# A change to a kernel

A Trainium2 kernel in Tile for eight cores. Each change is traced through the code before it is run; then its result is given, and at the end why.

## The inputs

From the reference program:

~~~python
D_MODEL = 2048
BATCH = 1
SEQ = 256
DEPTH = 1
D_MIX = D_MODEL
HEAD_DIM = 128
N_Q_HEADS = 8
N_KV_HEADS = 2
GROUP = N_Q_HEADS // N_KV_HEADS
ATTN_W = N_Q_HEADS * HEAD_DIM
LRU_W = D_MIX - ATTN_W
LRU_BLOCKS = 8
LRU_BW = LRU_W // LRU_BLOCKS
LRU_C = 8.0
CONV_W = 4
CONV_LEFT = 2
D_FF = 5632
PLE_DIM = 256
GRID_W = 64
ROPE_THETA = 10000.0
AXIS_DIM = HEAD_DIM // 2
Q_BLOCK = 128
EPS = 1e-6
IN_COLS = ATTN_W + 2 * N_KV_HEADS * HEAD_DIM + 2 * LRU_W
kernel_name = "hymba_style_bidir_attn_rglru_macaron_layer"
~~~

The reference program's inputs, by name, type and shape, before any split over the cores:

~~~text
x: bfloat16 [1, 256, 2048]
p: bfloat16 [1, 1, 256, 256]
norm_ffn1: bfloat16 [1, 2048]
w1_ffn1: bfloat16 [1, 2048, 5632]
w3_ffn1: bfloat16 [1, 2048, 5632]
w2_ffn1: bfloat16 [1, 5632, 2048]
norm_mix: bfloat16 [1, 2048]
w_in: bfloat16 [1, 2048, 3584]
q_norm: bfloat16 [1, 128]
k_norm: bfloat16 [1, 128]
conv_w: bfloat16 [1, 4, 1024]
conv_b: bfloat16 [1, 1024]
lru_wa: bfloat16 [1, 2, 8, 128, 128]
lru_ba: bfloat16 [1, 2, 8, 128]
lru_wi: bfloat16 [1, 2, 8, 128, 128]
lru_bi: bfloat16 [1, 2, 8, 128]
lru_lambda: bfloat16 [1, 2, 1024]
w_out: bfloat16 [1, 2048, 2048]
norm_ffn2: bfloat16 [1, 2048]
w1_ffn2: bfloat16 [1, 2048, 5632]
w3_ffn2: bfloat16 [1, 2048, 5632]
w2_ffn2: bfloat16 [1, 5632, 2048]
norm_ple: bfloat16 [1, 2048]
w_ple_gate: bfloat16 [1, 2048, 2048]
w_ple_proj: bfloat16 [1, 256, 2048]
norm_final: bfloat16 [2048]
~~~

## The kernel

This version passes the check below. Parts that the changes do not touch are left out, as marked.

~~~python
import math
import numpy as np
import concourse.bass as bass
from concourse import mybir
BF = mybir.dt.bfloat16
F16 = mybir.dt.float16
F32 = mybir.dt.float32
F32R = mybir.dt.float32r
AF = mybir.ActivationFunctionType
OP = mybir.AluOpType
AX = mybir.AxisListType
A8 = ("core_a", "core_b", "hbm")
EPS = 1e-6
S = 2.0 ** -7
SM = 2.0 ** -4
RC = math.sqrt(2048.0)
def input_shard_spec():
    col = (None, None, A8)
    return {
        "w1_ffn1": col, "w3_ffn1": col, "w2_ffn1": (None, A8, None),
        "w1_ffn2": col, "w3_ffn2": col, "w2_ffn2": col,
        "w_out": col, "w_ple_gate": col, "w_ple_proj": col,
# ... lines 23 to 29 left out
def _rope_tables():
    tok = np.arange(256)
    inv = (10000.0 ** (-np.arange(0, 64, 2, dtype=np.float32) / 64)).astype(np.float32)
    ang = np.concatenate([(tok // 64)[:, None].astype(np.float32) * inv, (tok % 64)[:, None].astype(np.float32) * inv], axis=1)
    c, s = np.cos(ang).astype(np.float32), np.sin(ang).astype(np.float32)
    cc = np.repeat(c, 2, axis=1)
    ss = np.stack([-s, s], axis=-1).reshape(256, 128)
    tab = np.stack([cc, ss], axis=1).reshape(2, 128, 2, 128).transpose(1, 0, 2, 3)
    return np.ascontiguousarray(tab).astype(np.float16)
XC = [(0, 2), (2, 2), (4, 2), (6, 2), (8, 2), (10, 2), (12, 2), (14, 2)]
def kernel(tc, ins, outs):
    nc = tc.nc
    out = outs[0]
    ins = {k: (v if isinstance(v, bass.AP) else v[tuple(slice(None) for _ in v.shape)]) for k, v in ins.items()}
    V, A, P, T = nc.vector, nc.scalar, nc.gpsimd, nc.tensor
    def dve(out_, a, s1, op0, s2=None, op1=None):
        if op1 is None:
            return V.tensor_scalar(out_, a, s1, None, op0)
        return V.tensor_scalar(out_, a, s1, s2, op0, op1)
    dep = mybir.DependencyInfo(mybir.DependencyClass.Sync, mybir.DependencyReason.DATA)
    def after(a, b):
        tc.add_manual_dep(a.ins, b.ins.name, dep, reason="pace")
    queue = []
    def ld(dst, src, pace=None, hold=None):
        d = nc.sync.dma_start(out=dst, in_=src)
        if pace and len(queue) >= pace:
            after(d, queue[-pace])
        if hold is not None:
            after(d, hold)
        queue.append(d)
        return d
    from contextlib import ExitStack
    with ExitStack() as es:
# ... lines 63 to 66 left out
        fp = es.enter_context(tc.sbuf_pool(name="fp", bufs=10))
        pp = es.enter_context(tc.psum_pool(name="pp", bufs=8))
        es.enter_context(tc.manual_schedule(engines={mybir.EngineType.PE, mybir.EngineType.SP, mybir.EngineType.Pool}))
        def ps(shape=(128, 512), dt=F32):
            return pp.tile(list(shape), dt, name="ps", tag="ps")
        def sb(name, shape, dt=F32, tag=None):
            return ap.tile(list(shape), dt, name=name, tag=tag or name)
# ... lines 74 to 76 left out
        xo = sb("xo", (128, 2, 256), BF)
        ld(xo[:], ins["x"][0].rearrange("(t p) d -> p t d", p=128))
        idb = sb("idb", (128, 128), BF)
        P.memset(idb[:], 0.0)
        P.affine_select(out=idb[:], in_=idb[:], compare_op=OP.not_equal, fill=1.0, base=0, pattern=[[-1, 128]], channel_multiplier=1)
        vr0 = sb("vr0", (2, 128), BF)
        nc.scalar.dma_start(out=vr0[:], in_=ins["norm_ffn1"].rearrange("o (k p) -> (o k) p", p=128))
        def load_half(n, half, c, pace=None, hold=None, hold1=None):
            w1, w3 = ins[f"w1_ffn{n}"][0], ins[f"w3_ffn{n}"][0]
            lo, hi = (0, 384) if half == 0 else (384, 704)
            k0, nk = XC[c] if half == 0 else (4 * c, 4)
            W = hi - lo
            t = wp.tile([128, nk, 2, W], BF, name=f"wu{n}{half}{c}", tag=f"wu{half}{c}")
            for m, w in enumerate((w1, w3)):
                i, r0 = k0 // 8, k0 % 8
                src = w.rearrange("(r i p) f -> p i r f", i=2, p=128)[:, i, r0:r0 + nk, lo:hi]
                ld(t[:, :, m, :], src, pace, hold if m == 0 else hold1)
            return t
        wu1a = [load_half(1, 0, 0)]
        win = ins["w_in"][0].rearrange("(r i p) f -> p i r f", i=2, p=128)
        wi = sb("wi", (128, 2, 8, 448), BF)
        ones = sb("ones", (128, 128))
# ... lines 99 to 105 left out
        idr = sb("idr", (128, 128), F32R)
        A.copy(idr[:], idb[:])
        idh = sb("idh", (128, 128), F16)
        A.copy(idh[:], idb[:])
        up = sb("up", (128, 260), F16)
        V.memset(up[:, 0:2], 0.0)
        V.memset(up[:, 258:260], 0.0)
        g8 = [list(range(8))]
        G = [sb(f"G{b}", (128, 8, 256), F16) for b in range(6)]
        X1 = [[sb(f"X1{i}{t}", (128, 8, 128), F16) for t in range(2)] for i in range(2)]
        FO = [sb(f"FO{t}", (128, 8, 128)) for t in range(2)]
        S4 = [sb(f"S4{t}", (128, 8, 1)) for t in range(2)]
        MM = [[t[:].bitcast(F16)[:, 0:4, :].rearrange("p a f -> p (a f)").rearrange("p (r f) -> p r f", f=128) for t in tt] for tt in (FO, (G[0], G[2]))]
# ... lines 119 to 122 left out
        SS = [sb(f"SS{i}", (128, 8, 2)) for i in range(3)] + [sb(f"SS3{t}", (128, 8, 1)) for t in range(2)]
        KV = sb("KV", (128, 8, 64), F16)
        KM = sb("KM", (128, 8, 64), F16)
        shared = [t[:] for t in (*G, *X1[0], *X1[1], *SS, *FO, *S4, KV, KM)]
        with tc.collective(replica_groups=g8, shared_outs=shared, sems=40) as cc:
            semn = [0]
            def bcast(dst, src, **kw):
                s_ = cc.sems[semn[0]]
                semn[0] += 1
                kw = kw or dict(repeat="R p f -> S p R f")
                inc = cc.remote_dma_broadcast_einops(dst, src, remote_sem=s_, **kw)
                tr = cc.last_trigger
                cc.wait_inc(s_, inc, acquire=[dst])
                return tr
            def rstd(ss_ap, name, n):
                rs = sb(f"rs{name}", (128, n), F32R if len(name) == 1 else F32)
                P.tensor_tensor(rs[:], ss_ap, mhalf[:, 0:n], OP.pow)
                return rs
            def rbcast(rs, name, mul=1.0):
                pr_ = ps()
                for t in range(2):
                    T.matmul(pr_[:, t * 128:(t + 1) * 128], lhsT=rs[:, t:t + 1].to_broadcast([128, 128]), rhs=idr[:], start=True, stop=True, skip_group_check=True)
                R = sb(f"R{name}", (128, 256), F32, "R1" if name == "1" else "R0")
                A.activation(R[:], pr_[:, 0:256], AF.Identity, scale=RC * mul)
                return R
            def act(psa, psb, R, g, np_=128, dup=False):
                a1 = fp.tile([128, 256], F32, name="a1", tag="f")
                V.tensor_tensor(a1[0:np_], psa, R[0:np_], OP.mult)
                th = fp.tile([128, 256], F32, name="th", tag="f")
                A.activation(th[0:np_], a1[0:np_], AF.Tanh, scale=0.5)
                br = fp.tile([128, 256], F32, name="br", tag="f")
                V.scalar_tensor_tensor(br[0:np_], psb, 0.5 * S, R[0:np_], OP.mult, OP.mult)
                s1 = fp.tile([128, 256], F32, name="s1", tag="f")
                V.scalar_tensor_tensor(s1[0:np_], th[0:np_], 1.0, a1[0:np_], OP.add, OP.mult)
                op = V.tensor_tensor(g[0:np_], s1[0:np_], br[0:np_], OP.mult)
                if dup:
                    op = V.tensor_tensor(g[64:128], s1[0:np_], br[0:np_], OP.mult)
                return op
            def up1(pa, w, k0, ks, hk, tt=(0, 1)):
                for t in tt:
                    for k in ks:
                        for j in range(3):
                            for m in range(2):
                                T.matmul(pa[j][:, m * 256 + t * 128:m * 256 + (t + 1) * 128], lhsT=w[:, k - k0, m, j * 128:(j + 1) * 128], rhs=hk[k][t],
                                         start=(k == 0 and m == 0 and t == 0), stop=(k == 15), skip_group_check=True)
            def upA(pa, wu, c, hk, tt=(0, 1)):
                k0, nk = XC[c]
                up1(pa, wu[c], k0, range(k0, k0 + nk), hk, tt)
            def up2(pb, w, k, j, hk):
                for m in range(2):
                    for t in range(2):
                        T.matmul(pb[:, m * 256 + t * 128:m * 256 + (t + 1) * 128], lhsT=w[:, k % 4, m, j * 128:(j + 1) * 128], rhs=hk[k][t],
                                 start=(k == 0 and m == 0 and t == 0), stop=(k == 15), skip_group_check=True)
            def pack(wb, c):
                w_ = wp.tile([128, 4, 2, 64], BF, name="wt", tag=f"wt{c}")
                P.tensor_copy(w_[:], wb[c][:, :, :, 256:320])
                return w_
            def up3(pt, wt, c, hk):
                for k in range(4 * c, 4 * c + 4):
                    for t in range(2):
                        T.matmul(pt[:, t * 128:(t + 1) * 128], lhsT=wt[:, k % 4].rearrange("p m f -> p (m f)"), rhs=hk[k][t], start=(k == 0 and t == 0), stop=(k == 15), skip_group_check=True)
            lasttr = [None]
            lastsm = [None]
            def resid(i, tt, pd, xprev, xprevg, xnew, mul, gmul, dst, dt, pst):
                t0, n = tt[0], len(tt)
                tk = slice(t0 * 128, (t0 + n) * 128)
                m = qp.tile([128, n, 128], dt, name="xm", tag="xm")
                mf = m[:].rearrange("p t f -> p (t f)")
                lasttr[0] = V.scalar_tensor_tensor(mf, pd, gmul[:, i:i + 1], xprevg[:, i, tk], OP.mult, OP.add)
                for t in range(n):
                    bcast(dst[i][t0 + t], m[:, t, :])
                V.scalar_tensor_tensor(xnew[:, i, tk], pd, mul, xprev[:, i, tk], OP.mult, OP.add)
                sq = qp.tile([128, 256], BF, name="sq", tag="sq")
                A.activation(sq[:, 0:n * 128], xnew[:, i, tk], AF.Square)
                def fin():
                    for t in range(n):
                        o_, st = pst(t0 + t)
                        T.matmul(o_, lhsT=sq[:, t * 128:(t + 1) * 128], rhs=onesb[:], start=(i == 0 and st), stop=(i == 1), skip_group_check=True)
                return fin
            def pair(pss):
                return lambda t: (pss[:, t:t + 1], t == 0)
            def share(sm, ssd, nm):
                bcast(ssd[:], sm[:])
                sst = sb(f"sst{nm}", (128, 2))
                V.tensor_reduce(sst[:], ssd[:].rearrange("p r t -> p t r"), AX.X, OP.add)
                return sst
            def stat(pss, ssd, nm):
                sm = sb(f"sm{nm}", (128, 2))
                lastsm[0] = dve(sm[:], pss[:, 0:2], 256 * EPS, OP.add)
                return share(sm, ssd, nm)
            def warm(n):
                pw = ps()
                for _ in range(n):
                    T.matmul(pw[:, 0:256], lhsT=wrm[:, 0:128], rhs=wrm[:, 0:256], start=True, stop=True, skip_group_check=True)
# ... lines 217 to 224 left out
            def xsend(i):
                for t in range(2):
                    tp_ = T.transpose(px[:, i, t, :], xo[:, t, i * 128:(i + 1) * 128], idb[:])
                m = tp.tile([128, 2, 128], F16, name="xm", tag="xm")
                for t in range(2):
                    xop[0] = dve(m[:, t, :], px[:, i, t, :], vf[:, i:i + 1], OP.mult)
                    if i == 0 and t == 1:
                        xop.append(xop[0])
                    bcast(X1[i][t], m[:, t, :])
                return tp_
# ... lines 235 to 238 left out
            for t in range(2):
                jk = qp.tile([128, 256], BF, name="jk", tag="sq")
# ... lines 241 to 248 left out
            for b in range(5):
                t = wp.tile([128, 2048], BF, name=f"wd1{b}", tag=f"wd{b}")
                ld(t[:], ins["w2_ffn1"][0, b * 128:(b + 1) * 128])
                wd1.append(t)
            t = wp.tile([128, 2048], BF, name="wd15", tag="wd5")
# ... lines 254 to 263 left out
            def vec(src, n):
                r = nrow[0]
                nc.gpsimd.dma_start(out=vr[r:r + n, :], in_=src)
                nrow[0] += n
                return r
# ... lines 269 to 276 left out
            NV = nrow[0]
# ... lines 278 to 308 left out
            def ld_in(i, n_, pace=None, hold=None, rr=slice(0, 8)):
                lo, n, off = offs[n_]
                ld(wi[:, i, rr, lo:lo + n], win[:, i, rr, bass.ds(off, n)], pace, hold)
            def ld_kv(i, pace, hold=None):
                for g in range(2):
                    ld(wi[:, i, :, 128 + 32 * g:160 + 32 * g], win[:, i, :, bass.ds(koff + 128 * g, 32)], pace, hold)
# ... lines 315 to 320 left out
            def ld_wo(c, pace=None, hold=None):
                ld(wo[:, c * 4:(c + 1) * 4, :], ins["w_out"][0, c * 512:(c + 1) * 512].rearrange("(k p) d -> p k d", p=128), pace, hold)
# ... lines 323 to 345 left out
            cp = sb("cp", (128, 2))
# ... lines 347 to 353 left out
            def rsum(i, tt):
                psm = ps()
                n = len(tt) * 128
                PR = PR0 if i == 0 else PR1[tt[0]]
                for r in range(8):
                    T.matmul(psm[:, 0:n], lhsT=idh[:], rhs=PR[:, r, :], start=(r == 0), stop=(r == 7), skip_group_check=True)
                if not pss1:
                    pss1.append(ps())
                return resid(i, tt, psm[:, 0:n], xT, xTg, x1, 0.5 / S, gm[:, 0, :], X1, F16, pair(pss1[0]))
            trs_ = []
            pd = [ps() for _ in range(4)]
            def dmm(o_, st, b, d, tk):
                T.matmul(o_, lhsT=wd1[b][:, d * 128:(d + 1) * 128], rhs=g1[b][:, tk], start=(b == 0 and st), stop=(b == 5), skip_group_check=True)
# ... lines 367 to 379 left out
            for t in range(2):
# ... lines 381 to 393 left out
                if t == 0:
                    ld_kv(1, None, lastev)
                    ld(lw[:, 0], ins["lru_wa"][0, :, 0].rearrange("d i j -> i d j"))
                    ld(lw[:, 1], ins["lru_wi"][0, :, 0].rearrange("d i j -> i d j"))
                    fin0 = rsum(0, (0, 1))
            ld_in(1, 1, None, lastev)
            TC = sb("TC", (128, 2, 2, 128))
            TS = sb("TS", (128, 2, 2, 128))
            for t in range(2):
                for m in range(2):
                    after(V.tensor_tensor(TC[:, t, m, :], tabs[:, t, 0, :], gq[:, m, :], OP.mult), lastev)
                    gsw = gq[:, m, :].rearrange("p (a b) -> p a b", b=2)[:, :, ::-1]
                    after(V.tensor_tensor(TS[:, t, m, :].rearrange("p (a b) -> p a b", b=2), tabs[:, t, 1, :].rearrange("p (a b) -> p a b", b=2), gsw, OP.mult), lastev)
            pq, pu, py, pkv = ps(), ps(), ps(), ps((128, 2, 64))
            def proj(i, what, rr=range(8), tt=(0, 1)):
                for t in tt:
                    for r in rr:
                        kw = dict(start=(i == 0 and r == 0 and t == 0), stop=(i == 1 and r == 7), skip_group_check=True)
                        xt, tk = X1[i][t][:, r, :], slice(t * 128, (t + 1) * 128)
                        if what == "u":
                            T.matmul(pu[:, tk], lhsT=wi[:, i, r, 192:320], rhs=xt, **kw)
                        elif what == "y":
                            T.matmul(py[:, tk], lhsT=wi[:, i, r, 320:448], rhs=xt, **kw)
                        elif what == "q":
                            T.matmul(pq[:, t * 256:t * 256 + 128], lhsT=xt, rhs=wi[:, i, r, 0:128], **kw)
                        else:
                            T.matmul(pkv[:, t, :], lhsT=xt, rhs=wi[:, i, r, 128:192], **kw)
            proj(0, "q")
            proj(0, "kv")
            proj(0, "u", tt=(0,))
            fin1b = rsum(1, (1,))
            proj(0, "u", tt=(1,))
            ld_in(0, 2, None, lasttr[0], slice(0, 4))
            fin0()
            fin1a()
            proj(1, "kv", tt=(0,))
            proj(1, "q", tt=(0,))
            fin1b()
            es2 = ExitStack()
            es2.enter_context(tc.manual_schedule(engines={mybir.EngineType.Activation, mybir.EngineType.DVE}))
            pqv = pq[:].rearrange("p (t f) -> p t f", t=2)
            KVt = KV[:].rearrange("p r (t f) -> p t r f", t=2)
            ssq = sb("ssq", (128, 4))
            def sums(m, src):
                for t in range(2):
                    jk2 = tp.tile([128, 128], BF, name="jk2", tag="jk2")
                    j_ = jk2[:] if m == 0 else jk2[:].rearrange("p (a b) -> p a b", b=32)
                    A.activation(j_, src(t), AF.Square, accum_out=ssq[:, m * 2 + t:m * 2 + t + 1])
            mq = [sb(f"mq{m}", (128, 2)) for m in range(2)]
            rq = [sb(f"rq{m}", (128, 2)) for m in range(2)]
            def rmsq(m):
                V.scalar_tensor_tensor(mq[m][:], ssq[:, 2 * m:2 * m + 2], 1.0 if m == 0 else 1.0 / 128, em[:, m, :], OP.mult, OP.add)
            def un(v):
                return v.rearrange("p t (a b) -> p t a b", b=2)
            def sw(v):
                return un(v)[:, :, :, ::-1]
            sst1 = stat(pss1[0], SS[1], "1")
            rs1 = rstd(sst1[:], "1", 2)
            proj(1, "u", tt=(0,))
            proj(1, "kv", tt=(1,))
            proj(1, "u", tt=(1,))
            for g in range(2):
                src = pkv[:, :, 32 * g:32 + 32 * g].unsqueeze(1).to_broadcast([128, 4, 2, 32])
                cKM = (A.copy if g else V.tensor_copy)(KM[:, 4 * g:4 * g + 4, :].rearrange("p s (t f) -> p s t f", t=2), src)
            proj(1, "q", tt=(1,))
            R1 = rbcast(rs1, "1", 1.0 / S)
            bcast(KV[:], KM[:], rearrange="R p S f -> S p R f")
            ld_in(0, 2, None, cKM, slice(4, 8))
            ld_in(1, 2)
            for c in range(4):
                ld_wo(c)
            wu2a = [load_half(2, 0, c, 6) for c in range(3)]
            gf0 = sb("gf0", (128, 256), BF)
            ld(gf0[:], ins["norm_final"].unsqueeze(0).to_broadcast([128, 256]))
            pin = sb("pin", (128, 2, 256), BF)
            ld(pin[:], ins["p"][0, 0].rearrange("(t p) d -> p t d", p=128))
            wpp = sb("wpp", (128, 2, 256), BF)
            ld(wpp[:], ins["w_ple_proj"][0].rearrange("(k p) d -> p k d", p=128))
            em = sb("em", (128, 2, 2))
            dve(em[:, 0, :], sst1[:], 128 * EPS * S * S / 2048, OP.mult)
            dve(em[:, 1, :], sst1[:], EPS * S * S / 2048, OP.mult)
            rv = sb("rv", (128, 2))
            dve(rv[:], rs1[:].bitcast(F32), SM * RC / S, OP.mult)
            t1 = sb("t1", (128, 2, 128), F32, "tabs")
            t2 = sb("t2", (128, 2, 2, 128))
            qr0 = sb("qr0", (128, 2, 128), F16)
            qr1 = sb("qr1", (128, 2, 128), F16)
            sums(0, lambda t: pqv[:, t, 0:128])
            V.tensor_tensor(up[:, 2:258], pu[:, 0:256], R1[:], OP.mult)
            puc = ps()
            for j in range(4):
                T.matmul(puc[:, 0:256], lhsT=dcw[:, j, :], rhs=up[:, j:j + 256], start=(j == 0), stop=(j == 3), skip_group_check=True)
            proj(0, "y", range(4))
            V.tensor_tensor(t1[:], pqv[:, :, 0:128], TC[:, :, 0, :], OP.mult)
            rmsq(0)
            t1k = sb("t1k", (128, 2, 128))
            P.tensor_tensor(t1k[:].rearrange("p t (r f) -> p t r f", f=32), KVt[:, :, 0:4, :], TC[:, :, 1, :].rearrange("p t (r f) -> p t r f", f=32), OP.mult)
            sums(1, lambda t: KVt[:, t, 0:4, :])
            for t in range(2):
                kp = KVt[:, t, 0:4, :].rearrange("p r (a b) -> p r a b", b=2)[:, :, :, ::-1]
                V.tensor_tensor(t2[:, 1, t].rearrange("p (r a b) -> p r a b", r=4, b=2), kp, TS[:, t, 1, :].rearrange("p (r a b) -> p r a b", r=4, b=2), OP.mult)
            V.tensor_tensor(un(t2[:, 0]), sw(pqv[:, :, 0:128]), un(TS[:, :, 0, :]), OP.mult)
            rmsq(1)
            V.tensor_tensor(qr1[:], t1k[:], t2[:, 1], OP.add)
            V.tensor_tensor(qr0[:], t1[:], t2[:, 0], OP.add)
            for m in (0, 1):
                P.tensor_tensor(rq[m][:], mq[m][:], mhalf[:, 0:2], OP.pow)
            es_, rnk = rq
            uh = sb("uh", (128, 256), F16)
            A.activation(uh[:], puc[:, 0:256], AF.Identity, bias=vv[:, r_cb:r_cb + 1])
            ptq, ptk = ps((128, 256), F16), ps()
            trs = sb("trs", (128, 2, 2, 256), F32)
            at = sb("at", (128, 2, 256), F32)
            tz = sb("tz", (128, 2, 256), F32)
            a2 = sb("a2", (128, 2, 256), F32)
            pz = [ps(), ps()]
            for m in range(2):
                for d in range(2):
                    T.matmul(pz[m][:, d * 256:(d + 1) * 256], lhsT=lw[:, m, d, :], rhs=uh[:], start=True, stop=True, skip_group_check=True)
            proj(0, "y", range(4, 8))
            for t in range(2):
                T.transpose(ptq[:, t * 128:(t + 1) * 128], qr0[:, t, :], idh[:])
            for m in range(2):
                for d in range(2):
                    A.activation(trs[:, m, d], pz[m][:, d * 256:(d + 1) * 256], AF.Tanh, bias=hb[:, 2 * m + d:2 * m + d + 1], scale=0.5)
            wz = sb("wz", (128, 2, 256), F32, "xT")
            dve(wz[:, 0], trs[:, 0, 0], cp[:, 0:1], OP.mult, cp[:, 0:1], OP.add)
            P.tensor_scalar(wz[:, 1], trs[:, 0, 1], cp[:, 1:2], cp[:, 1:2], OP.mult, OP.add)
            A.activation(at[:], wz[:], AF.Exp)
            A.activation(tz[:], wz[:], AF.Tanh, scale=-1.0)
            dgk = sb("dgk", (128, 2, 128), F16)
            for t in range(2):
                dve(dgk[:, t, :], idh[:], rnk[:, t:t + 1], OP.mult)
            proj(1, "y", tt=(0,))
            for t in range(2):
                T.matmul(ptk[:, t * 128:(t + 1) * 128], lhsT=qr1[:, t, :], rhs=dgk[:, t, :], start=True, stop=True, skip_group_check=True)
            qT = sb("qT", (128, 256), F16)
            V.tensor_copy(qT[:], ptq[:])
            kT = sb("kT", (128, 256), F16)
            V.tensor_copy(kT[:], ptk[:, 0:256])
            vs = sb("vs", (128, 2, 128), F16)
            for t in range(2):
                P.tensor_scalar(vs[:, t, :].rearrange("p (r f) -> p r f", f=32), KVt[:, t, 4:8, :], rv[:, t:t + 1], None, OP.mult)
            sqa = sb("sqa", (128, 2, 256), F32, "xTg")
            for d in range(2):
                P.tensor_tensor(sqa[:, d], at[:, d], at[:, d], OP.mult)
            proj(1, "y", tt=(1,))
            psc = [ps(), ps()]
            for t in range(2):
                T.matmul(psc[t][:, 0:256], lhsT=qT[:, t * 128:(t + 1) * 128], rhs=kT[:], start=True, stop=True, skip_group_check=True)
            warm(8)
            c0 = math.sqrt(2.0 / math.pi)
            yy = fp.tile([128, 256], F32, name="yy", tag="f")
            V.tensor_tensor(yy[:], py[:, 0:256], R1[:], OP.mult)
            mx = sb("mx", (128, 2))
            nm = sb("nm", (128, 2))
            V.tensor_reduce(mx[:, 0:1], psc[0][:, 0:256], AX.X, OP.max)
            V.scalar_tensor_tensor(nm[:, 0:1], mx[:, 0:1], -1.0, es_[:, 0:1], OP.mult, OP.mult)
            V.tensor_reduce(mx[:, 1:2], psc[1][:, 0:256], AX.X, OP.max)
            V.scalar_tensor_tensor(nm[:, 1:2], mx[:, 1:2], -1.0, es_[:, 1:2], OP.mult, OP.mult)
            pe = [sb(f"pe{t}", (128, 256), F16) for t in range(2)]
            sme = [sb(f"sme{t}", (128, 1)) for t in range(2)]
            for t in range(2):
                A.activation(pe[t][:], psc[t][:, 0:256], AF.Exp, bias=nm[:, t:t + 1], scale=es_[:, t:t + 1], accum_out=sme[t][:])
            yt = fp.tile([128, 256], F32, name="yt", tag="f")
            V.scalar_tensor_tensor(yt[:], yy[:], 0.044715 * c0, yy[:], OP.mult, OP.mult)
            yi = fp.tile([128, 256], F32, name="yi", tag="f")
            V.scalar_tensor_tensor(yi[:], yt[:], c0, yy[:], OP.add, OP.mult)
            ty = fp.tile([128, 256], F32, name="ty", tag="f")
            A.activation(ty[:], yi[:], AF.Tanh)
            mmt = [sb(f"mm{d}", (128, 256)) for d in range(2)]
            iu = [fp.tile([128, 256], F32, name=f"iu{d}", tag="f") for d in range(2)]
            ppT = [ps(), ps()]
            prT = [sb(f"prT{t}", (128, 2, 128), F16) for t in range(2)]
            gy = fp.tile([128, 256], F32, name="gy", tag="f")
            bx = [fp.tile([128, 256], F32, name=f"bx{d}", tag="f") for d in range(2)]
            P.tensor_tensor(iu[1][:], trs[:, 1, 1], uh[:], OP.mult)
            P.tensor_tensor(iu[1][:], iu[1][:], uh[:], OP.add)
            ma = [sb(f"ma{t}", (128, 128), F16) for t in range(2)]
            pav = [ps((128, 128)), ps((128, 128))]
            for t in range(2):
                ri = sb(f"ri{t}", (128, 1))
                V.reciprocal(ri[:], sme[t][:])
                dgr = sb(f"dgr{t}", (128, 128), F16)
                dve(dgr[:], idh[:], ri[:], OP.mult)
                for s_ in range(2):
                    T.matmul(ppT[t][:, s_ * 128:(s_ + 1) * 128], lhsT=pe[t][:, s_ * 128:(s_ + 1) * 128], rhs=dgr[:], start=True, stop=True, skip_group_check=True)
                warm(2)
                if t == 0:
                    for d in range(2):
                        V.scalar_tensor_tensor(a2[:, d], sqa[:, d], 1.0, tz[:, d], OP.add, OP.mult)
                        A.activation(mmt[d][:], a2[:, d], AF.Sqrt)
            def av(t):
                for s_ in range(2):
                    T.matmul(pav[t][:], lhsT=vs[:, s_, :], rhs=prT[t][:, s_, :], start=(s_ == 0), stop=(s_ == 1), skip_group_check=True)
            V.tensor_copy(prT[0][:].rearrange("p s f -> p (s f)"), ppT[0][:, 0:256])
            av(0)
            V.scalar_tensor_tensor(iu[0][:], trs[:, 1, 0], 1.0, uh[:], OP.add, OP.mult)
            V.tensor_copy(prT[1][:].rearrange("p s f -> p (s f)"), ppT[1][:, 0:256])
            warm(2)
            av(1)
            maop = [V.tensor_copy(ma[0][:], pav[0][:])]
            V.scalar_tensor_tensor(gy[:], ty[:], 1.0, yy[:], OP.add, OP.mult)
            maop.append(A.copy(ma[1][:], pav[1][:]))
            for t in range(2):
                bcast(MM[0][t], ma[t][:])
            wu2a.append(load_half(2, 0, 3, None, maop[0], maop[1]))
            hh = [fp.tile([128, 256], F32, name=f"hh{d}", tag="f") for d in range(2)]
            for d in range(2):
                V.tensor_tensor(bx[d][:], iu[d][:], mmt[d][:], OP.mult)
            V.tensor_tensor_scan(hh[0][:], at[:, 0], bx[0][:], 0.0, OP.mult, OP.add)
            V.tensor_tensor_scan(hh[1][:, ::-1], at[:, 1, ::-1], bx[1][:, ::-1], 0.0, OP.mult, OP.add)
            ml = [sb(f"ml{t}", (128, 128), F16) for t in range(2)]
            mlop = []
            for t in range(2):
                tk = slice(t * 128, (t + 1) * 128)
                hsum = fp.tile([128, 128], F32, name="hsum", tag="f")
                V.tensor_tensor(hsum[:], hh[0][:, tk], hh[1][:, tk], OP.add)
                mlop.append(V.scalar_tensor_tensor(ml[t][:], hsum[:], 0.25 * SM, gy[:, tk], OP.mult, OP.mult))
                bcast(MM[1][t], ml[t][:])
            wu2a.append(load_half(2, 0, 4, None, mlop[0], mlop[1]))
            x1g = sb("x1g", (128, 2, 256))
            for i in range(2):
                A.activation(x1g[:, i, :], x1[:, i, :], AF.Identity, scale=vv[:, r_f2 + i:r_f2 + i + 1])
            gf = sb("gf", (128, 256), F32, "R1")
            A.activation(gf[:], gf0[:], AF.Identity, scale=RC)
            es2.close()
            warm(10)
            po = [[ps((128, 128)) for t in range(2)] for i in range(2)]
            for n, t, i in ((n, t, i) for n in range(2) for t in range(2) for i in range(2)):
                for r in range(8):
                    T.matmul(po[i][t][:], lhsT=wo[:, n * 8 + r, i * 128:(i + 1) * 128], rhs=MM[n][t][:, r, :],
                             start=(n == 0 and r == 0), stop=(n == 1 and r == 7), skip_group_check=True)
            x2 = sb("x2r", (128, 2, 256), F32, "xT")
            pss2 = ps()
            fins = []
            for t in range(2):
                for i in range(2):
                    fins.append(resid(i, (t,), po[i][t][:], x1, x1g, x2, 1.0 / SM, gm[:, 1, :], X2, BF, pair(pss2)))
            wu2a += [load_half(2, 0, c, 4, lasttr[0] if c == 5 else None) for c in (5, 6, 7)]
            wu2b = [load_half(2, 1, c, 4) for c in range(4)]
            wd2 = [wp.tile([128, 8, 256], BF, name=f"wd2{b}", tag=f"wd{b}") for b in range(5)] + [wp.tile([128, 4, 256], BF, name="wd25", tag="wd5")]
            wr = ins["w2_ffn2"][0].rearrange("(r f) d -> f r d", r=8)
            wtl = ins["w2_ffn2"][0].rearrange("(a two f) d -> two f a d", two=2, f=704)
            def ld_wd2(b, pace=None, hold=None):
                if b < 5:
                    return ld(wd2[b][:], wr[b * 128:(b + 1) * 128], pace, hold)
                for h_ in range(2):
                    ld(wd2[5][h_ * 64:(h_ + 1) * 64], wtl[h_, 640:704], pace, hold if h_ == 0 else None)
            for b in (0, 1):
                ld_wd2(b, 4)
            hk2 = [[X2[i][t][:, r, :] for t in range(2)] for i in range(2) for r in range(8)]
            gd = [t[:].bitcast(BF) for t in G]
            pa = [ps() for _ in range(3)]
            for t in range(2):
                for c in range(3):
                    upA(pa, wu2a, c, hk2, (t,))
            for f in fins:
                f()
            pre = tp.tile([128, 1], F32, name="pre", tag="s4")
            A.activation(pre[:], mhalf[:, 0:1], AF.Tanh)
            sst2 = stat(pss2, SS[2], "2")
            rs2 = rstd(sst2[:], "2", 2)
            for c in range(3, 8):
                upA(pa, wu2a, c, hk2)
                if c == 5:
                    R2 = rbcast(rs2, "2")
            wt2 = [pack(wu2b, c) for c in range(4)]
            x2g = sb("x2g", (128, 2, 256), F32, "x1g")
            for i in range(2):
                A.activation(x2g[:, i, :], x2[:, i, :], AF.Identity, scale=vple[:, i:i + 1])
            def gsend(psa, psb, b, np_=128):
                g = sb(f"g2{b}", (128, 256), BF, f"g1{b}")
                op = act(psa, psb, R2, g[:], np_, np_ < 128)
                bcast(gd[b], g[:])
                return op
            for j in range(3):
                gop = gsend(pa[j][:, 0:256], pa[j][:, 256:512], j)
                if j != 1:
                    ld_wd2(2 if j == 0 else 5, None, gop)
            wg = sb("wg", (128, 2, 8, 256), BF, "wi")
            wgr = ins["w_ple_gate"][0].rearrange("(r i p) d -> p i r d", i=2, p=128)
            pt = ps()
            for c in range(4):
# ... lines 678 to 687 left out
            for j in range(2):
                ld(wg[:, j], wgr[:, j])
            for r in range(0, 8, 2):
                V.tensor_copy(gd[5][64:128, r, :], gd[5][64:128, r + 1, :])
# ... lines 692 to 694 left out
            for k in range(2):
                for t in range(2):
                    T.transpose(ppt[:, k, t, :], pin[:, t, k * 128:(k + 1) * 128], idb[:])
            V.tensor_copy(pT[:], ppt[:].rearrange("p i t f -> p i (t f)"))
            pss3 = [ps(), ps()]
            def pst3(t):
                return pss3[t][:, 0:1], True
            def down2(o_, i, tk, bb):
                for b in bb:
                    if b == 5:
                        for a in range(4):
                            T.matmul(o_, lhsT=wd2[5][:, a, i * 128:(i + 1) * 128], rhs=gd[5][:, 2 * a, tk], start=False, stop=False, skip_group_check=True)
                        continue
                    for r in range(8):
                        T.matmul(o_, lhsT=wd2[b][:, r, i * 128:(i + 1) * 128], rhs=gd[b][:, r, tk], start=(b == 0 and r == 0), stop=(b == 4 and r == 7), skip_group_check=True)
            def res3(i, tt, o_):
                return resid(i, tt, o_, x2, x2g, x3, 0.5 / S, gm[:, 2, :], X3, BF, pst3)
            es3 = ExitStack()
            es3.enter_context(tc.manual_schedule(engines={mybir.EngineType.Activation, mybir.EngineType.DVE}))
            hpp = sb("hpp", (128, 2, 256), F32, "tabs")
            def ple():
                for t in range(2):
                    ppl = ps()
                    for k in range(2):
                        T.matmul(ppl[:, 0:256], lhsT=pT[:, k, t * 128:(t + 1) * 128], rhs=wpp[:, k, :], start=(k == 0), stop=(k == 1))
                    dve(hpp[:, t, :], ppl[:, 0:256], 0.5, OP.mult)
            pd = ps()
            pd0 = ps((128, 128))
# ... lines 723 to 731 left out
            def xadd(t, fin):
                fin()
                sm = sb(f"sm3{t}", (128, 1))
                dve(sm[:], pss3[t][:, 0:1], 256 * EPS, OP.add)
                bcast(SS[3 + t][:], sm[:])
                px3 = ps()
                for i in range(2):
                    T.transpose(px3[:, i * 128:(i + 1) * 128], x3[:, i, t * 128:(t + 1) * 128], idr[:].bitcast(F32))
                V.tensor_tensor(xpp[:, t, :], px3[:, 0:256], hpp[:, t, :], OP.add)
            def xstat(t):
                sst = sb(f"sst3{t}", (128, 1))
                V.tensor_reduce(sst[:], SS[3 + t][:].rearrange("p r o -> p (r o)"), AX.X, OP.add)
                rh.append(rstd(sst[:], f"3{t}", 1))
            pd1 = ps((128, 128))
            down2(pd1[:], 1, slice(128, 256), (0, 1, 2, 5))
# ... lines 747 to 752 left out
            def gate(i, t):
                for r in range(8):
                    T.matmul(pgt[t][:, 0:256], lhsT=X3[i][t][:, r, :], rhs=wg[:, i, r, :],
                             start=(i == 0 and r == 0), stop=(i == 1 and r == 7), skip_group_check=True)
# ... lines 757 to 764 left out
            for t in range(2):
                tg = fp.tile([128, 256], F32, name="tg", tag="f")
                A.activation(tg[:], pgt[t][:, 0:256], AF.Tanh, scale=rh[t][:, 0:1])
                x4 = fp.tile([128, 256], F32, name="x4", tag="f")
                V.tensor_tensor(x4[:], tg[:], hpp[:, t, :], OP.mult)
                V.tensor_tensor(x4[:], x4[:], xpp[:, t, :], OP.add)
                fm = tp.tile([128, 256], BF, name="fm", tag="fm")
                s4l = tp.tile([128, 1], F32, name="s4l", tag="s4l")
                jk3 = qp.tile([128, 256], BF, name="jk3", tag="sq")
# ... lines 774 to 777 left out
            for t in range(2):
                s4 = tp.tile([128, 1], F32, name="s4", tag="s4")
                V.tensor_reduce(s4[:], S4[t][:].rearrange("p r o -> p (r o)"), AX.X, OP.add)
                s4e = tp.tile([128, 1], F32, name="s4e", tag="s4e")
# ... lines 782 to 784 left out
                F = FO[t][:].bitcast(BF)
# ... lines 786 to 790 left out
~~~

## The check

Each version is built for the chip and then run in the instruction-level simulator with its race detector on. The run must end, and the outputs must be finite and agree with the reference within bounds. A version can fail by a data race, a semaphore race, a deadlock, NaN or inf, wrong values, a read of memory that it has not written, or a refusal by the build. The simulator fills memory that was never written with NaN and refuses most reads of bytes that still belong to an earlier tile. Tile gives a tile its slot at its first write; tiles of one tag take their slots in the order in which the code first writes them, while other ready work may be reordered; a deadlock over slots is found when the kernel is built.

## Change 1, to the kernel above

~~~diff
--- before.py
+++ after.py
@@ -138,10 +138,13 @@
                 rs = sb(f"rs{name}", (128, n), F32R if len(name) == 1 else F32)
                 P.tensor_tensor(rs[:], ss_ap, mhalf[:, 0:n], OP.pow)
                 return rs
-            def rbcast(rs, name, mul=1.0):
+            def rbps(rs):
                 pr_ = ps()
                 for t in range(2):
                     T.matmul(pr_[:, t * 128:(t + 1) * 128], lhsT=rs[:, t:t + 1].to_broadcast([128, 128]), rhs=idr[:], start=True, stop=True, skip_group_check=True)
+                return pr_
+            def rbcast(rs, name, mul=1.0, pr_=None):
+                pr_ = pr_ or rbps(rs)
                 R = sb(f"R{name}", (128, 256), F32, "R1" if name == "1" else "R0")
                 A.activation(R[:], pr_[:, 0:256], AF.Identity, scale=RC * mul)
                 return R
@@ -456,19 +459,15 @@
                 src = pkv[:, :, 32 * g:32 + 32 * g].unsqueeze(1).to_broadcast([128, 4, 2, 32])
                 cKM = (A.copy if g else V.tensor_copy)(KM[:, 4 * g:4 * g + 4, :].rearrange("p s (t f) -> p s t f", t=2), src)
             proj(1, "q", tt=(1,))
-            R1 = rbcast(rs1, "1", 1.0 / S)
+            warm(3)
+            pR1 = rbps(rs1)
+            warm(7)
             bcast(KV[:], KM[:], rearrange="R p S f -> S p R f")
             ld_in(0, 2, None, cKM, slice(4, 8))
             ld_in(1, 2)
             for c in range(4):
                 ld_wo(c)
-            wu2a = [load_half(2, 0, c, 6) for c in range(3)]
-            gf0 = sb("gf0", (128, 256), BF)
-            ld(gf0[:], ins["norm_final"].unsqueeze(0).to_broadcast([128, 256]))
-            pin = sb("pin", (128, 2, 256), BF)
-            ld(pin[:], ins["p"][0, 0].rearrange("(t p) d -> p t d", p=128))
-            wpp = sb("wpp", (128, 2, 256), BF)
-            ld(wpp[:], ins["w_ple_proj"][0].rearrange("(k p) d -> p k d", p=128))
+            wu2a = [load_half(2, 0, c, 6) for c in range(2)]
             em = sb("em", (128, 2, 2))
             dve(em[:, 0, :], sst1[:], 128 * EPS * S * S / 2048, OP.mult)
             dve(em[:, 1, :], sst1[:], EPS * S * S / 2048, OP.mult)
@@ -478,25 +477,28 @@
             t2 = sb("t2", (128, 2, 2, 128))
             qr0 = sb("qr0", (128, 2, 128), F16)
             qr1 = sb("qr1", (128, 2, 128), F16)
+            pus = fp.tile([128, 256], F32, name="pus", tag="f")
+            V.tensor_copy(pus[:], pu[:, 0:256])
             sums(0, lambda t: pqv[:, t, 0:128])
-            V.tensor_tensor(up[:, 2:258], pu[:, 0:256], R1[:], OP.mult)
+            R1 = rbcast(None, "1", 1.0 / S, pR1)
+            V.tensor_tensor(t1[:], pqv[:, :, 0:128], TC[:, :, 0, :], OP.mult)
+            V.tensor_tensor(un(t2[:, 0]), sw(pqv[:, :, 0:128]), un(TS[:, :, 0, :]), OP.mult)
+            V.scalar_tensor_tensor(up[:, 2:258], pR1[:, 0:256], RC / S, pus[:], OP.mult, OP.mult)
             puc = ps()
             for j in range(4):
                 T.matmul(puc[:, 0:256], lhsT=dcw[:, j, :], rhs=up[:, j:j + 256], start=(j == 0), stop=(j == 3), skip_group_check=True)
             proj(0, "y", range(4))
-            V.tensor_tensor(t1[:], pqv[:, :, 0:128], TC[:, :, 0, :], OP.mult)
-            rmsq(0)
             t1k = sb("t1k", (128, 2, 128))
             P.tensor_tensor(t1k[:].rearrange("p t (r f) -> p t r f", f=32), KVt[:, :, 0:4, :], TC[:, :, 1, :].rearrange("p t (r f) -> p t r f", f=32), OP.mult)
             sums(1, lambda t: KVt[:, t, 0:4, :])
+            rmsq(0)
             for t in range(2):
                 kp = KVt[:, t, 0:4, :].rearrange("p r (a b) -> p r a b", b=2)[:, :, :, ::-1]
                 V.tensor_tensor(t2[:, 1, t].rearrange("p (r a b) -> p r a b", r=4, b=2), kp, TS[:, t, 1, :].rearrange("p (r a b) -> p r a b", r=4, b=2), OP.mult)
-            V.tensor_tensor(un(t2[:, 0]), sw(pqv[:, :, 0:128]), un(TS[:, :, 0, :]), OP.mult)
+            V.tensor_tensor(qr0[:], t1[:], t2[:, 0], OP.add)
             rmsq(1)
             V.tensor_tensor(qr1[:], t1k[:], t2[:, 1], OP.add)
-            V.tensor_tensor(qr0[:], t1[:], t2[:, 0], OP.add)
-            for m in (0, 1):
+            for m in (1, 0):
                 P.tensor_tensor(rq[m][:], mq[m][:], mhalf[:, 0:2], OP.pow)
             es_, rnk = rq
             uh = sb("uh", (128, 256), F16)
@@ -517,18 +519,17 @@
                 for d in range(2):
                     A.activation(trs[:, m, d], pz[m][:, d * 256:(d + 1) * 256], AF.Tanh, bias=hb[:, 2 * m + d:2 * m + d + 1], scale=0.5)
             wz = sb("wz", (128, 2, 256), F32, "xT")
+            P.tensor_scalar(wz[:, 1], trs[:, 0, 1], cp[:, 1:2], cp[:, 1:2], OP.mult, OP.add)
+            qT = sb("qT", (128, 256), F16)
+            V.tensor_copy(qT[:], ptq[:])
+            dgk = sb("dgk", (128, 2, 128), F16)
+            for t in range(2):
+                dve(dgk[:, t, :], idh[:], rnk[:, t:t + 1], OP.mult)
+            for t in range(2):
+                T.matmul(ptk[:, t * 128:(t + 1) * 128], lhsT=qr1[:, t, :], rhs=dgk[:, t, :], start=True, stop=True, skip_group_check=True)
             dve(wz[:, 0], trs[:, 0, 0], cp[:, 0:1], OP.mult, cp[:, 0:1], OP.add)
-            P.tensor_scalar(wz[:, 1], trs[:, 0, 1], cp[:, 1:2], cp[:, 1:2], OP.mult, OP.add)
             A.activation(at[:], wz[:], AF.Exp)
             A.activation(tz[:], wz[:], AF.Tanh, scale=-1.0)
-            dgk = sb("dgk", (128, 2, 128), F16)
-            for t in range(2):
-                dve(dgk[:, t, :], idh[:], rnk[:, t:t + 1], OP.mult)
-            proj(1, "y", tt=(0,))
-            for t in range(2):
-                T.matmul(ptk[:, t * 128:(t + 1) * 128], lhsT=qr1[:, t, :], rhs=dgk[:, t, :], start=True, stop=True, skip_group_check=True)
-            qT = sb("qT", (128, 256), F16)
-            V.tensor_copy(qT[:], ptq[:])
             kT = sb("kT", (128, 256), F16)
             V.tensor_copy(kT[:], ptk[:, 0:256])
             vs = sb("vs", (128, 2, 128), F16)
@@ -537,14 +538,13 @@
             sqa = sb("sqa", (128, 2, 256), F32, "xTg")
             for d in range(2):
                 P.tensor_tensor(sqa[:, d], at[:, d], at[:, d], OP.mult)
+            proj(1, "y", tt=(0,))
+            psc = [ps(), ps()]
+            for t in range(2):
+                T.matmul(psc[t][:, 0:256], lhsT=qT[:, t * 128:(t + 1) * 128], rhs=kT[:], start=True, stop=True, skip_group_check=True)
             proj(1, "y", tt=(1,))
-            psc = [ps(), ps()]
-            for t in range(2):
-                T.matmul(psc[t][:, 0:256], lhsT=qT[:, t * 128:(t + 1) * 128], rhs=kT[:], start=True, stop=True, skip_group_check=True)
-            warm(8)
+            warm(12)
             c0 = math.sqrt(2.0 / math.pi)
-            yy = fp.tile([128, 256], F32, name="yy", tag="f")
-            V.tensor_tensor(yy[:], py[:, 0:256], R1[:], OP.mult)
             mx = sb("mx", (128, 2))
             nm = sb("nm", (128, 2))
             V.tensor_reduce(mx[:, 0:1], psc[0][:, 0:256], AX.X, OP.max)
@@ -555,6 +555,8 @@
             sme = [sb(f"sme{t}", (128, 1)) for t in range(2)]
             for t in range(2):
                 A.activation(pe[t][:], psc[t][:, 0:256], AF.Exp, bias=nm[:, t:t + 1], scale=es_[:, t:t + 1], accum_out=sme[t][:])
+            yy = fp.tile([128, 256], F32, name="yy", tag="f")
+            V.tensor_tensor(yy[:], py[:, 0:256], R1[:], OP.mult)
             yt = fp.tile([128, 256], F32, name="yt", tag="f")
             V.scalar_tensor_tensor(yt[:], yy[:], 0.044715 * c0, yy[:], OP.mult, OP.mult)
             yi = fp.tile([128, 256], F32, name="yi", tag="f")
@@ -567,8 +569,11 @@
             prT = [sb(f"prT{t}", (128, 2, 128), F16) for t in range(2)]
             gy = fp.tile([128, 256], F32, name="gy", tag="f")
             bx = [fp.tile([128, 256], F32, name=f"bx{d}", tag="f") for d in range(2)]
-            P.tensor_tensor(iu[1][:], trs[:, 1, 1], uh[:], OP.mult)
-            P.tensor_tensor(iu[1][:], iu[1][:], uh[:], OP.add)
+            for d in range(2):
+                P.tensor_tensor(iu[d][:], trs[:, 1, d], uh[:], OP.mult)
+                P.tensor_tensor(iu[d][:], iu[d][:], uh[:], OP.add)
+            P.tensor_tensor(gy[:], ty[:], yy[:], OP.mult)
+            P.tensor_tensor(gy[:], gy[:], yy[:], OP.add)
             ma = [sb(f"ma{t}", (128, 128), F16) for t in range(2)]
             pav = [ps((128, 128)), ps((128, 128))]
             for t in range(2):
@@ -588,16 +593,14 @@
                     T.matmul(pav[t][:], lhsT=vs[:, s_, :], rhs=prT[t][:, s_, :], start=(s_ == 0), stop=(s_ == 1), skip_group_check=True)
             V.tensor_copy(prT[0][:].rearrange("p s f -> p (s f)"), ppT[0][:, 0:256])
             av(0)
-            V.scalar_tensor_tensor(iu[0][:], trs[:, 1, 0], 1.0, uh[:], OP.add, OP.mult)
             V.tensor_copy(prT[1][:].rearrange("p s f -> p (s f)"), ppT[1][:, 0:256])
             warm(2)
             av(1)
-            maop = [V.tensor_copy(ma[0][:], pav[0][:])]
-            V.scalar_tensor_tensor(gy[:], ty[:], 1.0, yy[:], OP.add, OP.mult)
+            maop = [A.copy(ma[0][:], pav[0][:])]
             maop.append(A.copy(ma[1][:], pav[1][:]))
             for t in range(2):
                 bcast(MM[0][t], ma[t][:])
-            wu2a.append(load_half(2, 0, 3, None, maop[0], maop[1]))
+            wu2a.append(load_half(2, 0, 2, None, maop[0], maop[1]))
             hh = [fp.tile([128, 256], F32, name=f"hh{d}", tag="f") for d in range(2)]
             for d in range(2):
                 V.tensor_tensor(bx[d][:], iu[d][:], mmt[d][:], OP.mult)
@@ -611,12 +614,10 @@
                 V.tensor_tensor(hsum[:], hh[0][:, tk], hh[1][:, tk], OP.add)
                 mlop.append(V.scalar_tensor_tensor(ml[t][:], hsum[:], 0.25 * SM, gy[:, tk], OP.mult, OP.mult))
                 bcast(MM[1][t], ml[t][:])
-            wu2a.append(load_half(2, 0, 4, None, mlop[0], mlop[1]))
+            wu2a.append(load_half(2, 0, 3, None, mlop[0], mlop[1]))
             x1g = sb("x1g", (128, 2, 256))
             for i in range(2):
                 A.activation(x1g[:, i, :], x1[:, i, :], AF.Identity, scale=vv[:, r_f2 + i:r_f2 + i + 1])
-            gf = sb("gf", (128, 256), F32, "R1")
-            A.activation(gf[:], gf0[:], AF.Identity, scale=RC)
             es2.close()
             warm(10)
             po = [[ps((128, 128)) for t in range(2)] for i in range(2)]
@@ -630,7 +631,7 @@
             for t in range(2):
                 for i in range(2):
                     fins.append(resid(i, (t,), po[i][t][:], x1, x1g, x2, 1.0 / SM, gm[:, 1, :], X2, BF, pair(pss2)))
-            wu2a += [load_half(2, 0, c, 4, lasttr[0] if c == 5 else None) for c in (5, 6, 7)]
+            wu2a += [load_half(2, 0, c, 4, lasttr[0] if c == 4 else None) for c in (4, 5, 6, 7)]
             wu2b = [load_half(2, 1, c, 4) for c in range(4)]
             wd2 = [wp.tile([128, 8, 256], BF, name=f"wd2{b}", tag=f"wd{b}") for b in range(5)] + [wp.tile([128, 4, 256], BF, name="wd25", tag="wd5")]
             wr = ins["w2_ffn2"][0].rearrange("(r f) d -> f r d", r=8)
@@ -640,6 +641,12 @@
                     return ld(wd2[b][:], wr[b * 128:(b + 1) * 128], pace, hold)
                 for h_ in range(2):
                     ld(wd2[5][h_ * 64:(h_ + 1) * 64], wtl[h_, 640:704], pace, hold if h_ == 0 else None)
+            gf0 = sb("gf0", (128, 256), BF)
+            ld(gf0[:], ins["norm_final"].unsqueeze(0).to_broadcast([128, 256]))
+            pin = sb("pin", (128, 2, 256), BF)
+            ld(pin[:], ins["p"][0, 0].rearrange("(t p) d -> p t d", p=128))
+            wpp = sb("wpp", (128, 2, 256), BF)
+            ld(wpp[:], ins["w_ple_proj"][0].rearrange("(k p) d -> p k d", p=128))
             for b in (0, 1):
                 ld_wd2(b, 4)
             hk2 = [[X2[i][t][:, r, :] for t in range(2)] for i in range(2) for r in range(8)]
@@ -709,6 +716,8 @@
                         T.matmul(o_, lhsT=wd2[b][:, r, i * 128:(i + 1) * 128], rhs=gd[b][:, r, tk], start=(b == 0 and r == 0), stop=(b == 4 and r == 7), skip_group_check=True)
             def res3(i, tt, o_):
                 return resid(i, tt, o_, x2, x2g, x3, 0.5 / S, gm[:, 2, :], X3, BF, pst3)
+            gf = sb("gf", (128, 256), F32, "R1")
+            A.activation(gf[:], gf0[:], AF.Identity, scale=RC)
             es3 = ExitStack()
             es3.enter_context(tc.manual_schedule(engines={mybir.EngineType.Activation, mybir.EngineType.DVE}))
             hpp = sb("hpp", (128, 2, 256), F32, "tabs")
~~~

### Trace

1. Hunks in order.
- `rbcast` is split: `rbps` makes the PSUM tile (tag `ps`), and `rbcast` takes an optional `pr_`.
- At the R1 site: `warm(3)`, `pR1 = rbps(rs1)`, `warm(7)`; `wu2a` starts with c = 0, 1; the loads of `gf0`, `pin`, `wpp` leave.
- `pus` (tag `f`) copies `pu`; R1's activation follows `sums(0)`; `t1` and `t2[:, 0]` move up; `up` is formed from `pR1` and `pus`; `qr0` and `rmsq(0)` move; Pool does `rq[1]`, then `rq[0]`.
- `wz[:, 1]`, `qT`, `dgk`, `ptk` move ahead of `wz[:, 0]`.
- `proj(1, "y")` moves around `psc`; `warm(12)`; `yy` moves after the Exps.
- `iu[0]` and `gy` go to Pool; `maop[0]` goes to ScalarE.
- Chunks 2 and 3 take the `maop` and `mlop` holds, 4 to 7 follow `lasttr`; `gf0`, `pin`, `wpp` load after `wu2b`; `gf` moves to just before `es3`.

2. Is the new `up` the same number? Before: `pu * R1` with R1 = pr·RC·(1/S). Now `V.scalar_tensor_tensor(up[:, 2:258], pR1[:, 0:256], RC / S, pus[:], OP.mult, OP.mult)`: pr·RC/S·pu. Equal up to rounding. Its only PSUM tensor is `pR1`; `pus` is fp32 in SBUF, so the one-PSUM-input limit in the Trainium skill's PSUM page holds. `pus` is written by `V.tensor_copy(pus[:], pu[:, 0:256])`, after both `proj(1, "u")` calls.

3. ScalarE (`R1`) and VectorE (`up`) both read `pR1`, one bank. Can they collide? That page counts read against read as a collision, but this is one tile and Tile serialises two engines on a bank of one tensor. `pq` is shared likewise by `sums(0)` and `t1`/`t2`. No unguarded pair results.

4. Does `pr_ or rbps(rs)` misfire? R1 passes a tile and `rs=None`; R2 passes no `pr_`, so `rbps(rs2)` runs. Nothing printed makes a tile falsy.

5. PSUM slots: eight, taken at first write. Numbering from `pq`: pq 1, pkv 2, pu 3, the psm of `fin1b` 4, pss1 5 (written by `fin0()`), warm 6, pR1 7, warm 8, puc 9, py 10, pz0 11, pz1 12, ptq 13, ptk 14, psc0 15, psc1 16, warm 17, ppT0 18, warm 19, ppT1 20, warm 21, pav0 22, warm 23, pav1 24. Strictest reading: each waits for the tile eight earlier.
- puc 9 waits for pq. Its readers are `sums(0)`, `t1`, `t2[:, 0]`; the last two now stand before `up` on VectorE, and puc's matmul needs `up` anyway.
- py 10 waits for the KM copies; pz0 11 for `pus`; pz1 12 for the resid reads; ptq 13 for `sm1`.
- psc0 15 waits for pR1, freed by `R1` and `up`; warm 17 for puc, freed by `uh`, which pz already needed.
- ppT0 18 waits for py, read only by `yy`. `yy` now stands after the maxima and `nm`, but before `ri` and `dgr`, which ppT0 needs. py's last matmul precedes `warm(12)` on PE. No cycle.
- ppT1 waits for pz1 (the tanhs), pav0 for ptk (`kT`), pav1 for psc1 (Exp). All earlier.
Slots 6 to 8 replace tiles of the FFN1 phase, which is partly left out; live there are pq, pkv, pu, pss1 and at most a psm being drained, so room remains.

6. Tag `f`, 10 slots, in write order: pus 1, yy 2, yt 3, yi 4, ty 5, iu0 6, iu1 7, gy 8, bx0 9, bx1 10, hh0 11, hh1 12, hsum 13 and 14. Strictest reading again, each waiting for the tile ten earlier: hh0 waits for pus, free since `up`. hh1 waits for yy, whose last reader is Pool's second `gy` op; that needs only `ty` (ScalarE) and `yy` (VectorE, earlier). The hsums, on that reading, wait for yt and yi. `a1` of FFN2, on that reading, waits for ty, read by the first `gy` op. No cycle.

7. Fixed orders, looking for a cross-engine cycle.
- Pool: t1k, rq1, rq0, wz1, vs, sqa, iu0, iu1, gy. rq1 needs `rmsq(1)`, which needs `sums(1)`; wz1 needs `trs` from pz, from `uh`.
- VectorE: pus, t1, t2[0], up, `rmsq(0)`, t2[1], qr0, `rmsq(1)`, qr1, qT, dgk, wz0, kT. qT needs ptq, whose PE order is puc, y(0 to 3), pz, y(4 to 7), ptq; pz needs `uh`, from puc. dgk needs rq1. None needs wz0.
- PE: ptk needs dgk and qr1, then y, then psc needs qT and kT. `wz0` follows dgk, and nothing on PE before psc needs `at`.
- ScalarE: sums(0), R1, sums(1), uh, trs, Exp, Tanh, Exps of pe, ty, Sqrts, ma copies. The Exp of `at` waits for wz0, which precedes kT on VectorE; the pe Exps wait for psc, later.
Each wait points back.

8. Arithmetic moved to Pool: `trs*uh + uh` equals `(trs + 1)*uh`, and `ty*yy + yy` equals `(ty + 1)*yy`. Operands are SBUF tiles, so the Pool ban on PSUM is met. The second op reads its own output in the same partitions, so the cross-core stale read named on the Trainium skill's GPSIMD page does not arise.

9. The copy `A.copy(ma[0][:], pav[0][:])` reads PSUM on ScalarE, legal; it follows the Sqrts, which need a2, issued before the `prT` copies. The broadcasts keep their order, so the counter over `cc.sems` assigns the same semaphores.

10. Accumulation in `py`: `start` only at i=0, r=0, t=0; other matmuls between the calls go to other banks, so its written-bits survive.

11. Loads. `wu2a` receives 0,1 | 2 | 3 | 4,5,6,7, eight entries in the index order `upA` uses. `lasttr[0]` at c == 4 is the last resid, before this line. `gf0`, `pin`, `wpp` sit behind it on SP; their readers (gf, the `ppt` transposes, `ple`) come later in code. SP waits on nothing those readers produce.

12. `gf` reuses tag `R1`. R1's last reader is now `yy`, so gf waits for it; gf's reader lies in left-out lines near the end, after the new write. ScalarE is free-scheduled there; gf waits only on its load and that slot.

13. `wz` has tag `xT`, now first written by Pool; Tile orders that after the last read of xT in resid. `t1` (tag `tabs`) follows the TC/TS writes. SBUF growth is nil: `pus` is in an existing rotation.

14. No fault is found. The riskiest new access is ppT0 taking py's slot, on the strictest reading, after `yy` moved down; it is closed by `yy` standing before `V.reciprocal(ri[:], sme[t][:])` on VectorE. The forecast is a pass, with residual doubt in the left-out FFN1 slots.

Verdict before the run: it passes the check (chance of passing: 88 in 100).

### Result

The version passed the check.

## Why change 1 passed

A near version read memory that it had not written, or went out of bounds:

~~~text
concourse.bass_interp.WorkerFailure: Worker process crashed during simulation: 1 (exit code 1), 2 (exit code 1), 3 (exit code 1), 4 (exit code 1), 5 (exit code 1), 6 (exit code 1), 7 (exit code 1), 8 (exit code 1)
Worker 1 raised RuntimeError: Attempt to read data for sbuf tensor wz_1225 (id: 157) accessed memory that's potentially conflicting with
- xT_473 (line 73, id: 66)
(The other workers' errors are in this exception's `raised`, and on stderr.)
~~~

From that version to this one:

~~~diff
--- before.py
+++ after.py
@@ -521,6 +521,4 @@
             wz = sb("wz", (128, 2, 256), F32, "xT")
             P.tensor_scalar(wz[:, 1], trs[:, 0, 1], cp[:, 1:2], cp[:, 1:2], OP.mult, OP.add)
-            A.activation(at[:], wz[:], AF.Exp)
-            A.activation(tz[:], wz[:], AF.Tanh, scale=-1.0)
             qT = sb("qT", (128, 256), F16)
             V.tensor_copy(qT[:], ptq[:])
@@ -531,4 +529,6 @@
                 T.matmul(ptk[:, t * 128:(t + 1) * 128], lhsT=qr1[:, t, :], rhs=dgk[:, t, :], start=True, stop=True, skip_group_check=True)
             dve(wz[:, 0], trs[:, 0, 0], cp[:, 0:1], OP.mult, cp[:, 0:1], OP.add)
+            A.activation(at[:], wz[:], AF.Exp)
+            A.activation(tz[:], wz[:], AF.Tanh, scale=-1.0)
             kT = sb("kT", (128, 256), F16)
             V.tensor_copy(kT[:], ptk[:, 0:256])
~~~

The sharpest place is the ordering around `wz`. `A.activation(at[:], wz[:], AF.Exp)` and `A.activation(tz[:], wz[:], AF.Tanh, scale=-1.0)` read both halves. Pool writes `wz[:, 1]` early. The VectorE line `dve(wz[:, 0], trs[:, 0, 0], cp[:, 0:1], OP.mult, cp[:, 0:1], OP.add)` was moved below `dgk` and `ptk`, and this version keeps both activations after it. Each byte of `wz` is therefore written, under that name, before it is read.

The near version differs only in placing the two activations before the `dve` line. Its message says that a read of `wz_1225` met bytes potentially conflicting with `xT_473`. `wz` is allocated with tag `"xT"`, and in that version only `wz[:, 1]` is written ahead of the Exp in code order. The message names the two tensors but not the half; since the repair only puts the two reads after the write of `wz[:, 0]`, that half is the part that still belonged to `xT`.

The deciding rule is that Tile traces dependencies in code order, so a read written ahead of its producer gets no wait on it; the check then refuses bytes of an earlier tile.

The other moves hold too: `yy`, the last reader of `py`, stands before `V.reciprocal(ri[:], sme[t][:])`, and `ppT[0]` needs that chain through `dgr`.

On a chip. No chip run of this version is shown, and a pass in the simulator leaves that open.

The trace in hindsight. Step 7 came nearest to the deciding place: "The Exp of `at` waits for wz0, which precedes kT on VectorE". It used this to exclude a cycle, without saying that the code order of the `dve` and the Exp is what creates the wait. Step 13 looked only at the first writer of the `xT` slot, not at coverage of both halves. Step 14 named `ppT0` as the riskiest access, where the near run points to `wz`. The write-order counts of tags `ps` and `f` hold. The pass settles, for the build, the doubt over the left-out FFN1 tiles in step 5; step 12 also rested on a left-out reader of `gf`.

To carry over. When a change moves one of several partial writes of a reused tile, check that every line reading the whole tile still stands after the last partial write in code order.
